# A change to a kernel

A Trainium2 kernel in Tile for eight cores. Each change is traced through the code before it is run; then its result is given, and at the end why.

## The inputs

From the reference program:

~~~python
D_MODEL = 1024
BATCH = 1
SEQ = 256
DEPTH = 2
CTX_LEN = 256
GRID_W = 64
POOL_GROUPS = 4
POOL_WINDOWS = (2, 4, 8, 16)
POOL_GROUP_DIM = 64
POOL_WIDTH = POOL_GROUPS * POOL_GROUP_DIM
NA_HEADS = 4
NA_HEAD_DIM = 64
NA_WIDTH = NA_HEADS * NA_HEAD_DIM
NA_WIN_ROWS = 8
NA_WIN_COLS = 16
NA_QCOLS = 16
NA_KCOLS = NA_QCOLS + NA_WIN_COLS
SGU_GROUPS = 4
SGU_GROUP_DIM = 64
SGU_WIDTH = SGU_GROUPS * SGU_GROUP_DIM
SGU_CHUNK = 128
MLA_HEADS = 4
MLA_Q_RANK = 256
MLA_KV_RANK = 128
MLA_NOPE_DIM = 64
MLA_ROPE_DIM = 32
MLA_V_DIM = 64
MLA_WIDTH = MLA_HEADS * MLA_V_DIM
MLA_SCALE = (MLA_NOPE_DIM + MLA_ROPE_DIM) ** -0.5
ROPE_BASE = 10000.0
ATTN_Q_BLOCK = 128
MIX_WIDTH = POOL_WIDTH + NA_WIDTH + SGU_WIDTH + MLA_WIDTH
IN_A = POOL_WIDTH
IN_B = 3 * NA_WIDTH
IN_C = 2 * SGU_WIDTH
IN_D = MLA_Q_RANK + MLA_KV_RANK + MLA_ROPE_DIM
OFF_B = IN_A
OFF_C = OFF_B + IN_B
OFF_D = OFF_C + IN_C
IN_WIDTH = OFF_D + IN_D
N_EXPERTS = 16
N_EXPERT_GROUPS = 4
TOP_K = 2
D_EXPERT = 256
~~~

The reference program's inputs, by name, type and shape, before any split over the cores:

~~~text
x: bfloat16 [1, 256, 1024]
c: bfloat16 [1, 1024]
ctx: bfloat16 [1, 256, 1024]
c_ctx: bfloat16 [1024]
ada_w: bfloat16 [2, 1024, 6144]
ada_b: bfloat16 [2, 6144]
norm1_g: bfloat16 [2, 1024]
norm2_g: bfloat16 [2, 1024]
w_in: bfloat16 [2, 1024, 1952]
w_out: bfloat16 [2, 1024, 1024]
pool_w: bfloat16 [2, 4, 64, 64]
pool_s: bfloat16 [2, 256]
na_rpb: bfloat16 [2, 4, 15, 31]
sgu_norm_g: bfloat16 [2, 256]
sgu_w: bfloat16 [2, 4, 128, 128]
sgu_b: bfloat16 [2, 4, 128]
mla_q_norm_g: bfloat16 [2, 256]
mla_w_uq: bfloat16 [2, 256, 384]
mla_kv_norm_g: bfloat16 [2, 128]
mla_w_ukv: bfloat16 [2, 128, 512]
router_w: bfloat16 [1024, 16]
router_b: bfloat16 [16]
moe_w_gate: bfloat16 [2, 16, 1024, 256]
moe_w_up: bfloat16 [2, 16, 1024, 256]
moe_w_down: bfloat16 [2, 16, 256, 1024]
final_g: bfloat16 [1024]
~~~

## The kernel

This version passes the check below. Parts that the changes do not touch are left out, as marked.

~~~python
import numpy as np
import ml_dtypes
import concourse.bass as bass
from concourse import mybir
BF = mybir.dt.bfloat16
HF = mybir.dt.float16
F32 = mybir.dt.float32
ACTF = mybir.ActivationFunctionType
ALU = mybir.AluOpType
AX = mybir.AxisListType
G8 = [list(range(8))]
EPS = 1e-6
# ... lines 13 to 66 left out
def kernel(tc, ins, outs):
# ... lines 68 to 79 left out
    V, S, P, T, Y = nc.vector, nc.scalar, nc.gpsimd, nc.tensor, nc.sync
    def act(out, in_, func, **kw):
        return nc.scalar.activation(out=out, in_=in_, func=func, **kw)
    import contextlib
    with contextlib.ExitStack() as es:
# ... lines 85 to 88 left out
        def t_(shape, dt, name, tag=None):
            return sb.tile(shape, dt, name=name, tag=tag) if tag else sb.tile(shape, dt, name=name)
        def w_(shape, dt, name):
            return wk.tile(shape, dt, name=name, tag=name)
# ... lines 93 to 95 left out
        def big(name):
            return pb.tile([128, 512], F32, name=name, tag="big")
        def small(name):
            return pz.tile([128, 512], F32, name=name, tag="small")
# ... lines 100 to 103 left out
        cst = t_([128, 512], BF, "cst")
        xrow = t_([64, 1024], BF, "xrow", tag="xrow")
        ada = [t_([128, 6144], BF, "ada0", tag="ada")]
# ... lines 107 to 112 left out
        idb, flip, mask = cst[:, 0:128], cst[:, 128:256], cst[:, 256:512]
# ... lines 114 to 126 left out
        def load_win_a(l, mid=None):
# ... lines 128 to 137 left out
        def load_win_b(l, mid=None):
# ... lines 139 to 159 left out
        ones = t_([128, 128], BF, "ones")
# ... lines 161 to 170 left out
        V.tensor_copy(out=cT[:], in_=psc[:])
        ce = t_([128, 2], F32, "ce")
        V.tensor_scalar(out=ce[:], in0=cT[:], scalar1=-80.0, scalar2=None, op0=ALU.max)
        act(ce[:], ce[:], ACTF.Exp, scale=-1.0)
        V.tensor_scalar(out=ce[:], in0=ce[:], scalar1=1.0, scalar2=None, op0=ALU.add)
        V.reciprocal(out=ce[:], in_=ce[:])
        sc = t_([128, 2], HF, "sc")
        V.tensor_tensor(out=sc[:], in0=cT[:], in1=ce[:], op=ALU.mult)
        vec = t_([128, 136], F32, "vec")
# ... lines 180 to 182 left out
        class Modulation:
            def __init__(self, l, c0, c1):
                self.l, self.c0, self.c1, self.n = l, c0, c1, c1 - c0
            def partial(self):
                l, c0, n = self.l, self.c0, self.n
                ps = small("psm")
                for o in range(n):
                    T.matmul(ps[:, 2 * o : 2 * o + 2], ada[l][:, 128 * (c0 + o) : 128 * (c0 + o) + 128], sc[:], start=True, stop=True)
                mine = w_([128, 96], F32, "mine")
                V.tensor_copy(out=mine[:, 0 : 2 * n], in_=ps[:, 0 : 2 * n])
                self.every = every = t_([128, 8, 96], F32, f"ev{l}{c0}", tag="ev")[:, :, 0 : 2 * n]
                with tc.collective(replica_groups=G8, shared_outs=[every], sems=1) as cc:
                    (recv,) = cc.sems
                    inc = cc.remote_dma_broadcast_einops(every, mine[:, 0 : 2 * n], remote_sem=recv, repeat="R p f -> S p R f")
                    cc.wait_inc(recv, inc, acquire=[every])
                    sent.append(cc.last_trigger)
            def finish(self):
                l, c0, c1, n = self.l, self.c0, self.c1, self.n
                red = w_([128, 96], F32, "red")
                V.tensor_reduce(out=red[:, 0 : 2 * n], in_=self.every.rearrange("p r c -> p c r"), axis=AX.X, op=ALU.add)
                V.tensor_tensor(
                    out=MOD[l][:, c0:c1, :],
                    in0=red[:, 0 : 2 * n].rearrange("p (m v) -> p m v", v=2),
                    in1=vec[:, 48 * l + c0 : 48 * l + c1].unsqueeze(2).to_broadcast([128, n, 2]),
                    op=ALU.add,
                )
                for which, A, gcol in ((1, A1, 96), (4, A2, 112)):
                    if c0 <= 8 * which < c1:
                        V.scalar_tensor_tensor(out=A[l][:], in0=MOD[l][:, 8 * which : 8 * which + 8, :], scalar=1.0,
                                               in1=vec[:, gcol + 8 * l : gcol + 8 * l + 8].unsqueeze(2).to_broadcast([128, 8, 2]), op0=ALU.add, op1=ALU.mult)
        def modv(l, which, v):
            return MOD[l][:, 8 * which : 8 * which + 8, v]
        mod_a = Modulation(0, 0, 16)
        def bc(ap, n=32):
            return ap.unsqueeze(2).to_broadcast([128, ap.shape[1], n])
        def inv_rms_a(x):
            sq = w_([128, 8, 32], BF, "sq")
            ms = small("ms")
            for hf in range(2):
                act(sq[:, 4 * hf : 4 * hf + 4], x[:, 4 * hf : 4 * hf + 4], ACTF.Square)
                for k in range(4 * hf, 4 * hf + 4):
                    T.matmul(ms[:, 0:32], ones[:], sq[:, k, :], start=(k == 0), stop=(k == 7))
            return ms
        def inv_rms_b(ms):
            lr = w_([128, 32], F32, "lr")
            act(lr[:], ms[:, 0:32], ACTF.Ln, scale=1.0 / 1024, bias=eps[:])
            act(lr[:], lr[:], ACTF.Exp, scale=-0.5)
            return lr[:].unsqueeze(1).to_broadcast([128, 8, 32])
# ... lines 231 to 238 stand in the diff
            def apply(self, out_h, out_f=None):
                t1 = self.t1
                V.tensor_tensor(out=t1[:], in0=t1[:], in1=self.lrb, op=ALU.mult)
                ready = V.tensor_tensor(out=out_h[:], in0=t1[:], in1=bc(self.b), op=ALU.add)
                if out_f is not None:
                    V.tensor_tensor(out=out_f[:], in0=t1[:], in1=bc(self.b), op=ALU.add)
# ... lines 245 to 260 left out
        xT = [t_([128, 8, 32], F32, f"xT{v}") for v in range(2)]
        XN, psx = [], []
        def plain(v):
            psx.append(pz.tile([128, 8, 32], BF, name=f"psx{v}", tag="small"))
            for k in range(8):
                T.transpose(psx[v][:, k, :], xrow[32 * v : 32 * v + 32, 128 * k : 128 * k + 128], idb[32 * v : 32 * v + 32, 32 * v : 32 * v + 32])
            lrb = inv_rms_b(inv_rms_a(psx[v]))
            act(xT[v][:], psx[v][:], ACTF.Copy)
            xb = w_([128, 8, 32], HF, "hb")
            ready.append(V.tensor_tensor(out=xb[:], in0=psx[v][:], in1=lrb, op=ALU.mult))
# ... lines 271 to 273 left out
        mod_a.partial()
        plain(1)
        psv = pz.tile([128, 96 + 40], BF, name="psv", tag="small")
        T.transpose(psv[:, 0:96], vr1[:], idb[0:96, 0:96])
        T.transpose(psv[:, 96:136], vr2[:], idb[0:40, 0:40])
        V.tensor_copy(out=vec[:], in_=psv[:])
# ... lines 280 to 286 stand in the diff
        Y.dma_start(out=u0[:], in_=ins["mla_w_uq"].rearrange("l (j p) c -> p (l j) c", p=128))
        ukv = t_([128, 2, 128], BF, "ukv")
        Y.dma_start(out=ukv[:], in_=ins["mla_w_ukv"].rearrange("l p c -> p l c"))
        rope = t_([128, 384], F32, "rope")
        Y.dma_start(out=rope[64:128], in_=rkq_d[bass.ds(s, 1)].rearrange("a p f -> (a p) f"))
        ropek, ropeq = rope[:, 0:256], rope[:, 256:384]
        BA = []
        def load_bias(l):
            ba = t_([128, 2, 4, 64], BF, f"biasa{l}")
            rp = ins["na_rpb"]
            for qr in range(4):
                base = l * 465 + (7 - qr) * 31 + 15 - 63
                src = bass.AP(rp.tensor if hasattr(rp, "tensor") else rp, base, [[1, 64], [31, 4], [1, 64]])
# ... lines 300 to 306 left out
        def load_ada(l, c0, c1):
            for c in range(c0, c1, 1024):
                paced(Y.dma_start(out=ada[l][:, c : c + 1024], in_=ins["ada_w"][l, :, c : c + 1024]))
        wo, wg, wu, wd = [], [], [], []
# ... lines 311 to 321 left out
        def load_up(l, e, gate=None):
            for t, nm in ((wg[l], "moe_w_gate"), (wu[l], "moe_w_up")):
                for kk in range(0, 8, 4):
                    q = Y.dma_start(out=t[:, e, kk : kk + 4], in_=ins[nm][l, e].rearrange("(k p) f -> p k f", p=128)[:, kk : kk + 4])
                    if gate is not None:
                        after(q, gate)
                        gate = None
# ... lines 329 to 333 left out
        def mid0():
            Y.dma_start(out=cst[:, 128:512], in_=cst_d[:, 128:512])
# ... lines 336 to 343 left out
        Y.dma_start(out=band[:], in_=band_d[bass.ds(pid, 1)].rearrange("a (k p) f -> p (a k) f", p=128))
# ... lines 345 to 347 left out
        Y.dma_start(out=sgub[64:128], in_=ins["sgu_b"].rearrange("l g q -> g l q").to_broadcast([64, 2, 128]))
        load_ada(0, 2048, 6144)
        rw0 = t_([128, 8, 16], BF, "rw0")
        rb0 = t_([64, 16], BF, "rb0")
        load_wo(0)
        Y.dma_start(out=rw0[:], in_=ins["router_w"].rearrange("(k p) e -> p k e", p=128))
        Y.dma_start(out=rb0[:], in_=ins["router_b"][:].unsqueeze(0).to_broadcast([64, 16]))
# ... lines 355 to 363 stand in the diff
            for b in range(4):
                P.tensor_copy(out=uq[:, :, 96 + 8 * b : 104 + 8 * b], in_=u0[:, :, 64 + 8 * (b ^ 1) : 72 + 8 * (b ^ 1)])
        sm = t_([128, 4], F32, "sm")
        wsT = t_([128, 2, 128], BF, "wsT")
        rw = t_([128, 8, 16], F32, "rw")
        rb = t_([64, 16], F32, "rb")
        def small_tables():
            pss_ = pz.tile([128, 4], BF, name="pssm", tag="small")
            T.transpose(pss_[64:128], smb[:], idb[0:4, 0:4])
            V.tensor_copy(out=sm[64:128], in_=pss_[64:128])
            pst = pz.tile([128, 256], BF, name="pst", tag="small")
            for l in range(2):
                T.transpose(pst[:, 128 * l : 128 * l + 128], ws0[:, l], idb)
            V.tensor_copy(out=wsT[:].rearrange("p l q -> p (l q)"), in_=pst[:])
        def make_bias(l):
            bo = t_([128, 256], BF, f"biaso{l}")
            pfl = pb.tile([128, 2, 4, 64], F32, name=f"pfl{l}", tag="big")
            T.matmul(pfl[:].rearrange("p a b c -> p (a b c)"), flip, BA[l][:].rearrange("p a b c -> p (a b c)"), start=True, stop=True)
            for hf in range(2):
                V.tensor_tensor(
                    out=bo[:].rearrange("p (b r z t) -> p z b r t", b=2, r=4, z=2)[:, hf],
                    in0=pfl[:, bass.ds(s, 1), 2 * hf : 2 * hf + 2].rearrange("p a b (r t) -> p (a b) r t", t=16),
                    in1=mask.rearrange("p (b r z t) -> p z b r t", b=2, r=4, z=2)[:, hf], op=ALU.add)
            return bo
        KEY = {}
        def keyset(l):
            KEY[l] = dict(
                kna=w_([64, 512], HF, "kna"), kml=w_([96, 512], HF, "kml"),
                vml=w_([128, 4, 64], HF, "vml"), tok=w_([128, 4, 128], HF, "tok"))
        QRY = {}
        class InProj:
            def __init__(self, l, v, hl):
                self.l, self.v, self.hl = l, v, hl
                self.c = slice(256 * v, 256 * v + 256)
# ... lines 398 to 406 stand in the diff
                for k in range(8):
                    T.matmul(pa[:, 0:256], W4[l][:, k, 256:384], self.nat(k), start=(k == 0), stop=(k == 7))
                self.sqk = w_([128, 256], BF, "sqk")
                act(self.sqk[:], pa[:, 0:256], ACTF.Square)
                self.ckg = w_([128, 256], HF, "ckg")
                if v == 0:
                    act(self.ckg[:], pa[:, 0:256], ACTF.Copy, scale=gqk[:, 4 + l : 5 + l])
                else:
                    V.tensor_scalar(out=self.ckg[:], in0=pa[:, 0:256], scalar1=gqk[:, 4 + l : 5 + l], scalar2=None, op0=ALU.mult)
            def cq(self):
                l = self.l
                hown = self.hown
                self.pc = pc = big("pc")
                for j in range(2):
                    for k in range(8):
                        T.matmul(pc[:, 128 * j : 128 * j + 128], W4[l][:, k, 128 * j : 128 * j + 128], hown[:, k, :], start=(k == 0), stop=(k == 7))
                self.sqq = w_([128, 256], BF, "sqq")
                act(self.sqq[:], pc[:, 0:256], ACTF.Square)
                self.cqg = w_([128, 2, 128], HF, "cqg")
                for j in range(2):
                    V.tensor_scalar(out=self.cqg[:, j], in0=pc[:, 128 * j : 128 * j + 128], scalar1=gqk[:, 2 * l + j : 2 * l + j + 1], scalar2=None, op0=ALU.mult)
            def keys_na(self):
                l, v, K, c = self.l, self.v, self.K, self.c
                pa_ = big("pb_")
                for k in range(8):
                    T.matmul(pa_[:, 256:512], W1[l][:, k, :], self.nat(k), start=(k == 0), stop=(k == 7))
                act(K["kna"][:, c], pa_[0:64, 256:512], ACTF.Copy)
                if v == 0:
                    r1, r2 = (w_([128, 256], F32, "se") for i in range(2))
                    V.tensor_tensor(out=r1[64:96], in0=pa_[64:96, 256:512], in1=ropek[64:96], op=ALU.mult)
# ... lines 437 to 455 left out
            def q_na(self):
                l, hown = self.l, self.hown
                self.pc = pc = big("pd_")
                for k in range(8):
                    T.matmul(pc[:, 256:384], W3[l][:, k, :], hown[:, k, :], start=(k == 0), stop=(k == 7))
                self.qna = w_([64, 128], HF, "qna")
                act(self.qna[:], pc[0:64, 256:384], ACTF.Copy, scale=0.125)
            def q_ml(self):
                l, v, sqq, cqg = self.l, self.v, self.sqq, self.cqg
                pq = small("pq")
                for j in range(2):
                    T.matmul(pq[:, 0:128], ones[:], sqq[:, 128 * j : 128 * j + 128], start=(j == 0), stop=(j == 1))
# ... lines 468 to 470 left out
                act(rq[:], pq[:, 0:128], ACTF.Ln, scale=1.0 / 256, bias=eps[:])
                act(rq[:], rq[:], ACTF.Exp, scale=-0.5, bias=lnm[:])
                self.qml = qml = w_([96, 128], HF, "qml")
                if v == 0:
                    V.tensor_tensor(out=qml[0:64], in0=pq[0:64, 128:256], in1=rq[0:64], op=ALU.mult)
                    rtq = w_([128, 128], F32, "rtq")
                    V.tensor_tensor(out=rtq[64:128], in0=rq[64:128], in1=ropeq[64:128], op=ALU.mult)
                    r3, r4 = w_([128, 128], F32, "r3"), w_([128, 128], F32, "r4")
                    V.tensor_tensor(out=r3[64:96], in0=pq[64:96, 128:256], in1=rtq[64:96], op=ALU.mult)
                    V.tensor_tensor(out=r4[64:96], in0=pq[96:128, 128:256], in1=rtq[96:128], op=ALU.mult)
                    P.tensor_tensor(out=qml[64:96], in0=r3[64:96], in1=r4[64:96], op=ALU.add)
                else:
                    V.tensor_tensor(out=qml[:], in0=pq[0:96, 128:256], in1=rq[0:96], op=ALU.mult)
            def sgu(self):
                l, pc, hown = self.l, self.pc, self.hown
                for k in range(8):
                    T.matmul(pc[:, 384:448], hown[:, k, :], WT[l][:, k, 128:192], start=(k == 0), stop=(k == 7))
                xs = t_([128, 192], F32, f"gx{l}{self.v}", tag=f"gx")
                V.tensor_scalar(out=xs[:], in0=pc[:, 256:448], scalar1=-7.5, scalar2=None, op0=ALU.max)
                self.xs = xs
            def gelu(self, step):
# ... lines 492 to 506 stand in the diff
                    act(sv[:], self.ge[:, 128:192], ACTF.Square, accum_out=ssv[:])
                    act(ssv[:], ssv[:], ACTF.Ln, scale=1.0 / 64, bias=eps[:])
                    act(ssv[:], ssv[:], ACTF.Exp, scale=-0.5)
                if step == 4:
                    self.vg = w_([128, 64], HF, "vg")
                    V.tensor_scalar(out=self.vg[:], in0=self.ge[:, 128:192], scalar1=self.ssv[:], scalar2=None, op0=ALU.mult)
            def tok(self, pool):
                l, v, K = self.l, self.v, self.K
                pk = small("pk")
                n = 128 if pool else 64
                for j in range(2):
                    for k in range(8):
                        T.matmul(pk[:, 128 * j : 128 * j + n], self.nat(k)[:, 128 * j : 128 * j + 128], WT[l][:, k, 0:n], start=(k == 0), stop=(k == 7))
                act(K["tok"][:, 2 * v : 2 * v + 2, 0:n], pk[:, 0:256].rearrange("p (j c) -> p j c", j=2)[:, :, 0:n], ACTF.Copy)
        def st(ap):
            return ap.rearrange("p (r t) -> p r t", t=16)
        class Attend:
            def __init__(self, v, q, kT, vt, bias):
                self.v, self.q, self.kT, self.vt, self.bias = v, q, kT, vt, bias
                self.n, self.c0 = (512, 0) if v == 0 else (256, 256)
            def scores(self, ps):
                self.ps = ps
                q, kT, n, c0 = self.q, self.kT, self.n, self.c0
                if self.bias is not None:
                    T.matmul(ps[:, 0:256], idb, self.bias[:], start=True, stop=False)
                    T.matmul(ps[:, 0:256], q, kT[:, 0:256], start=False, stop=True)
# ... lines 533 to 538 stand in the diff
                act(pr[:, 0:n], ps, ACTF.Exp, bias=nm[:], accum_out=rs[:])
                self.rs = rs
            def diag(self):
                rs = self.rs
                V.reciprocal(out=rs[:], in_=rs[:])
                self.dg = w4_([128, 128], HF, "dg")
                V.tensor_scalar(out=self.dg[:], in0=idb, scalar1=rs[:], scalar2=None, op0=ALU.mult)
            def turn(self):
                n = self.n
                pt = big("psT")
                for j in range(n // 128):
                    T.matmul(pt[:, 128 * j : 128 * j + 128], self.pr[:, 128 * j : 128 * j + 128], self.dg[:], start=True, stop=True)
                self.pts = pts = w_([128, 512], HF, "pts")
                half = n // 2
                act(pts[:, 0:half], pt[:, 0:half], ACTF.Copy)
                V.tensor_copy(out=pts[:, half:n], in_=pt[:, half:n])
            def values(self, dst):
                po = small("po")
                nt = self.n // 128
                for j in range(nt):
                    T.matmul(po[0:64, 0:128], self.vt[:, (self.c0 // 128) + j, 0:64], self.pts[:, 128 * j : 128 * j + 128], start=(j == 0), stop=(j == nt - 1))
                V.tensor_copy(out=dst, in_=st(po[0:64, 0:128]))
        BIAS = {}
        class Mix:
            def __init__(self, l, v, I):
# ... lines 564 to 566 left out
                self.na = Attend(v, I.qna[:], K["kna"], K["tok"], BIAS[l] if v == 0 else None)
                self.mla = Attend(v, I.qml[:], K["kml"], K["vml"], None)
            def dst(self, pair, off):
                return self.ml[off : off + 64, :, pair, :]
            def pool(self):
                l, v, K = self.l, self.v, KEY[self.l]
                self.pd = pd = small("pd")
                for hf in range(2):
                    T.matmul(pd[0:64, 0:128], K["tok"][:, 2 * v + hf, 64:128], band[:, hf, :], start=(hf == 0), stop=(hf == 1))
                self.dT = w_([64, 128], HF, "dT")
                act(self.dT[:], pd[0:64, 0:128], ACTF.Copy)
            def pool2(self):
                l, pd = self.l, self.pd
                T.matmul(pd[64:128, 128:256], poolw[:, l], self.dT[:], start=True, stop=True)
                V.tensor_scalar(out=self.dst(0, 64), in0=st(pd[64:128, 128:256]), scalar1=sm[64:128, l : l + 1], scalar2=None, op0=ALU.mult)
            def gating(self):
                l = self.l
                pm = small("pm")
                T.matmul(pm[64:128, 0:128], self.I.vg[:], wsT[:, l], start=True, stop=True)
                mx = w_([128, 128], F32, "mx")
                V.scalar_tensor_tensor(out=mx[64:128], in0=pm[64:128, 0:128], scalar=sm[64:128, 2 + l : 3 + l], in1=sgub[64:128, l], op0=ALU.mult, op1=ALU.add)
                V.tensor_tensor(out=self.dst(1, 64), in0=st(mx[64:128]), in1=st(self.I.ge[64:128, 0:128]), op=ALU.mult)
# ... lines 589 to 591 left out
                return mr
        def gated_add(x, ps, gate):
            tg = w_([128, 4, 32], F32, "tg")
            V.tensor_tensor(out=tg[:], in0=ps.rearrange("p (m t) -> p m t", t=32), in1=bc(gate), op=ALU.mult)
            V.tensor_tensor(out=x, in0=x, in1=tg[:], op=ALU.add)
# ... lines 597 to 603 stand in the diff
                for hf in range(2):
                    pw = small(f"pwo{hf}")
                    for m in range(4 * hf, 4 * hf + 4):
                        i = 0
                        for hh in range(4):
                            for pair in range(2):
                                T.matmul(pw[:, 32 * (m % 4) : 32 * (m % 4) + 32], wo[l][:, hh, pair, 128 * m : 128 * m + 128], mrv[:, hh, pair], start=(i == 0), stop=(i == 7))
                                i += 1
                    k = slice(4 * hf, 4 * hf + 4)
                    gated_add(xT[v][:, k], pw[:, 0:128], gate[:, k])
# ... lines 614 to 620 stand in the diff
                self.h2f = w_([128, 8, 32], F32, "h2f")
                self.ready = self.norm.apply(h2b, self.h2f)
                return gather_h(h2b, f"2{self.l}{v}", f"hg{v}", STR[v])
            def logits(self, dst):
                pl = small("plg")
                for k in range(8):
                    T.matmul(pl[0:32, 0:16], self.h2f[:, k, :], rw[:, k, :], start=(k == 0), stop=(k == 7))
                V.tensor_scalar(out=dst, in0=pl[0:32, 0:16], scalar1=-87.0, scalar2=None, op0=ALU.max)
        def route(scr, n):
            def g_(shape, name):
                return w_([64] + shape, F32, name)[0:n]
            act(scr, scr, ACTF.Exp, scale=-1.0)
            V.tensor_scalar(out=scr, in0=scr, scalar1=1.0, scalar2=None, op0=ALU.add)
            V.reciprocal(out=scr, in_=scr)
            bs = g_([4, 2, 2], "bs")
            V.tensor_tensor(out=bs.rearrange("p g a b -> p (g a b)"), in0=scr, in1=rb[0:n], op=ALU.add)
# ... lines 637 to 644 left out
            V.tensor_tensor(out=t1, in0=t1, in1=t2, op=ALU.add)
            gm = g_([1], "gm")
            sel = g_([4, 4], "sel")
            V.tensor_tensor(out=sel, in0=bs.rearrange("p g a b -> p g (a b)"), in1=t2.unsqueeze(2).to_broadcast([n, 4, 4]), op=ALU.is_ge)
# ... lines 649 to 652 left out
            V.tensor_tensor(out=sel, in0=sel, in1=t1.unsqueeze(2).to_broadcast([n, 4, 4]), op=ALU.mult)
            V.tensor_reduce(out=gm, in_=self_, axis=AX.X, op=ALU.add)
            V.reciprocal(out=gm, in_=gm)
            V.tensor_scalar(out=self_, in0=self_, scalar1=gm, scalar2=None, op0=ALU.mult)
            dgt = t_([64, 16, 32], HF, f"dgt{n}", tag="dgt")
            for v in range(n // 32):
                r = slice(32 * v, 32 * v + 32)
                V.tensor_tensor(out=dgt[r], in0=self_[r].unsqueeze(2).to_broadcast([32, 16, 32]),
                                in1=idb[r, r].unsqueeze(1).to_broadcast([32, 16, 32]), op=ALU.mult)
            return dgt
        def route_send(dgt, nv):
            gsnd = t_([128, 8, 2, 64], HF, f"gsnd{nv}", tag="gsnd")
            for v in range(nv):
                r = slice(32 * v, 32 * v + 32)
                pg = small("pgb")
                T.matmul(pg[:], ones[r, :], dgt[r].rearrange("p e t -> p (e t)"), start=True, stop=True)
                act(gsnd[:, :, v], pg[:].rearrange("p (r f) -> p r f", r=8), ACTF.Copy)
            grc = t_([128, 8, 2, 64], HF, f"grc{nv}", tag="grc")
            f = 64 * nv
            if nv == 2:
                a2a(grc[:].rearrange("p r v f -> p r (v f)"), gsnd[:].rearrange("p r v f -> p r (v f)"), None)
            else:
                a2a(grc[:, :, 0], gsnd[:, :, 0], None)
            return [grc[:, :, v] for v in range(nv)]
        class Up:
            def __init__(self, l, hal2, e, hid):
                self.l, self.h, self.e, self.hid = l, hal2, e, hid
            def mm(self, w, name, ps=None, fs=range(2)):
                ps = big(name) if ps is None else ps
                for f in fs:
# ... lines 683 to 690 stand in the diff
                act(se[:], se[:], ACTF.Exp, scale=-1.0, bias=c40[:])
                act(se[:], se[:], ACTF.Ln, bias=1.0)
                self.sg = w_([128, 512], BF, "sg")
                act(self.sg[:], se[:], ACTF.Exp, scale=-1.0)
            def up(self, fs=range(2)):
                self.U = self.mm(wu[self.l], "pu_", None if 0 in fs else self.U, fs)
            def mul(self):
# ... lines 698 to 703 stand in the diff
                V.tensor_tensor(out=q, in0=q, in1=grc[:, :, 32 * e : 32 * e + 32].unsqueeze(1).to_broadcast([128, 2, 8, 32]), op=ALU.mult)
        def moe_down(l, v, hid, mid=None):
            ys = [t_([128, 8, 4, 32], BF, f"ys{i}_{l}{v}", tag=f"ys{i}") for i in range(2)]
            yr = [t_([128, 8, 128], BF, f"yr{i}_{l}{v}", tag=f"yr{i}") for i in range(2)]
            with tc.collective(replica_groups=G8, shared_outs=[yr[0][:], yr[1][:]], sems=2, stream=STR[v]) as cc:
                for half in range(2):
                    for mp in range(2):
                        py2 = big("py2")
                        for mi in range(2):
                            m = 4 * half + 2 * mp + mi
                            for j in range(4):
                                T.matmul(py2[:, 256 * mi : 256 * mi + 256], wd[l][:, j // 2, j % 2, 128 * m : 128 * m + 128], hid[:, j, :], start=(j == 0), stop=(j == 3))
                        dsty = ys[half][:, :, 2 * mp : 2 * mp + 2, :].rearrange("p r m t -> p m r t")
                        srcy = py2[:].rearrange("p (m r t) -> p m r t", m=2, t=32)
                        if mp == 0:
                            act(dsty, srcy, ACTF.Copy)
                        else:
                            V.tensor_copy(out=dsty, in_=srcy)
                    inc = cc.remote_dma_broadcast_einops(yr[half][:], ys[half][:].rearrange("p r m t -> p r (m t)"), remote_sem=cc.sems[half], rearrange="R p S f -> S p R f")
                    cc.wait_inc(cc.sems[half], inc, acquire=[yr[half][:]])
# ... lines 724 to 732 stand in the diff
                k = slice(4 * half, 4 * half + 4)
                gated_add(xT[v][:, k], pys[:, 0:128], gate[:, k])
        def modulated(v):
            hl = t_([128, 8, 8, 32], HF, f"h1_0{v}", tag=f"h1{v}")
            for k in range(8):
                d = hl[:, k].rearrange("p r t -> p (r t)")
                x_ = XN[v][:, k].rearrange("p r t -> p (r t)")
                if k in (1, 4, 6):
                    act(d, x_, ACTF.Identity, scale=A1[0][:, k, v : v + 1], bias=MOD[0][:, k, v : v + 1])
# ... lines 742 to 747 stand in the diff
        i0 = InProj(0, 0, modulated(0))
        i0.ckv()
# ... lines 750 to 834 stand in the diff
        load_bias(1)
        for i in load_win_a(1):
            paced(i)
        load_win_b(1)
        load_wo(1)
        o1.logits(scr[32:64])
        dgt = route(scr[:], 64)
        u1_.mul()
        v0_ = Up(0, hal1, 0, hid1)
        v1_ = Up(0, hal1, 1, hid1)
        v0_.gate()
# ... lines 846 to 867 stand in the diff
        hb = w_([128, 8, 32], HF, "hb")
        n0.apply(hb)
        H0 = gather_h(hb, "10", "h10", "lat")
        resid(0, 1, yr1)
        n1 = Norm(xT[1], A1[1][:, :, 1], modv(1, 0, 1))
        n1.stats()
# ... lines 874 to 880 left out
        i0 = InProj(1, 0, H0)
        i1 = InProj(1, 1, H1)
        i0.ckv()
        i0.halve()
        i0.cq()
        i0.keys_na()
# ... lines 887 to 951 stand in the diff
        fin = t_([64, 1024], BF, "fin", tag="xrow")[0:32]
        act(fin[:, 0:512], po[0][0:32], ACTF.Copy, scale=fr[:])
        V.tensor_scalar(out=fin[:, 512:1024], in0=po[1][0:32], scalar1=fr[:], scalar2=None, op0=ALU.mult)
        fall = [t_([128, (12, 8)[i], 512], BF, f"fall{i}", tag=("ada", "wd")[i])[0:32, 0:8] for i in range(2)]
        with tc.collective(replica_groups=G8, shared_outs=fall, sems=2, stream="lat") as cc:
# ... lines 957 to 962 left out
~~~

## The check

Each version is built for the chip and then run in the instruction-level simulator with its race detector on. The run must end, and the outputs must be finite and agree with the reference within bounds. A version can fail by a data race, a semaphore race, a deadlock, NaN or inf, wrong values, a read of memory that it has not written, or a refusal by the build. The simulator fills memory that was never written with NaN and refuses most reads of bytes that still belong to an earlier tile. Tile gives a tile its slot at its first write; tiles of one tag take their slots in the order in which the code first writes them, while other ready work may be reordered; a deadlock over slots is found when the kernel is built. The race detector takes semaphore waits and drains, with what follows from them, as order. Queue order serves between TensorE's matmuls and transposes, except in the row-tile case below; on another engine it does not order a compute instruction's write after an earlier compute instruction's read, whatever the distance. It also counts as data races, when nothing orders them, two engines on one PSUM bank and 32-partition quadrant, reads included; two matmuls from different row tiles of one tiling mode into one bank and quadrant; and two Pool instructions in which different Q7 cores both read or both write the same 16 partitions, the cores being counted from each operand's start partition. A wait on an engine's compute instruction covers its earlier compute instructions. Most reads of SBUF or PSUM bytes last written under another tensor's name are refused, padding included.

## Change 1, to the kernel above

~~~diff
--- before.py
+++ after.py
@@ -231,8 +231,10 @@
         class Norm:
             def __init__(self, x, a, b):
                 self.x, self.a, self.b = x, a, b
-            def stats(self):
+            def stats(self, mid=None):
                 self.ms = inv_rms_a(self.x)
+                if mid is not None:
+                    mid()
                 self.t1 = w_([128, 8, 32], F32, "t1")
                 V.tensor_tensor(out=self.t1[:], in0=self.x[:], in1=bc(self.a), op=ALU.mult)
                 self.lrb = inv_rms_b(self.ms)
@@ -280,7 +282,6 @@
         psmb = pz.tile([128, 6], BF, name="psgb", tag="small")
         T.transpose(psmb[:], g_r[:], idb[0:6, 0:6])
         gqk = t_([128, 6], F32, "gqk")
-        V.tensor_copy(out=gqk[:], in_=psmb[:])
         after(win_a[1], ready[0])
         after(win_a[2], ready[1])
         u0 = t_([128, 4, 96], BF, "uq0")
@@ -355,9 +356,10 @@
         moe_tiles(0)
         load_up(0, 0)
         mod_a.finish()
-        pfill = small("fill")
-        for _ in range(6):
-            T.matmul(pfill[:], ones[:], ada[0][:, 0:512], start=True, stop=True)
+        def warm(n):
+            pfill = small("fill")
+            for _ in range(n):
+                T.matmul(pfill[:], ones[:], cst[:], start=True, stop=True)
         uq = t_([128, 4, 128], BF, "uq")
         def query_tables():
             P.tensor_copy(out=uq[:, :, 0:96], in_=u0[:])
@@ -398,9 +400,9 @@
                 self.K = KEY[l]
             def nat(self, k):
                 return self.hl[:, k].rearrange("p r t -> p (r t)")
-            def halve(self):
+            def halve(self, eng=V):
                 self.hown = hown = w_([128, 8, 128], HF, "hown")
-                V.tensor_copy(out=hown[:].rearrange("p k (r t) -> p k r t", t=16), in_=self.hl[:, :, :, bass.ds(s * 16, 16)])
+                eng.tensor_copy(out=hown[:].rearrange("p k (r t) -> p k r t", t=16), in_=self.hl[:, :, :, bass.ds(s * 16, 16)])
             def ckv(self):
                 l, v = self.l, self.v
                 self.pa = pa = big("pa")
@@ -492,15 +494,16 @@
                 if step == 0:
                     z, xs = t_([128, 192], F32, f"gz{self.l}{self.v}", tag="gz"), self.xs
                     self.z, self.ge = z, w_([128, 192], F32, "ge")
-                    V.scalar_tensor_tensor(out=z[:], in0=xs[:], scalar=0.044715, in1=xs[:], op0=ALU.mult, op1=ALU.mult)
-                    V.scalar_tensor_tensor(out=z[:], in0=z[:], scalar=1.0, in1=xs[:], op0=ALU.add, op1=ALU.mult)
+                    P.tensor_tensor(out=z[:], in0=xs[:], in1=xs[:], op=ALU.mult)
+                    P.tensor_scalar(out=z[:], in0=z[:], scalar1=0.044715, scalar2=1.0, op0=ALU.mult, op1=ALU.add)
+                    P.tensor_tensor(out=z[:], in0=z[:], in1=xs[:], op=ALU.mult)
                 if step == 1:
                     z = self.z
                     act(z[:], z[:], ACTF.Exp, scale=-1.5957691216057308)
                     act(z[:], z[:], ACTF.Ln, bias=1.0)
                     act(z[:], z[:], ACTF.Exp, scale=-1.0)
                 if step == 2:
-                    V.tensor_tensor(out=self.ge[:], in0=self.xs[:], in1=self.z[:], op=ALU.mult)
+                    P.tensor_tensor(out=self.ge[:], in0=self.xs[:], in1=self.z[:], op=ALU.mult)
                 if step == 3:
                     sv, self.ssv = w_([128, 64], F32, "sv"), w_([128, 1], F32, "ssv")
                     ssv = self.ssv
@@ -533,6 +536,9 @@
                     T.matmul(ps[:, 256:512], q, kT[:, 256:512], start=True, stop=True)
                 else:
                     T.matmul(ps, q, kT[:, c0 : c0 + n], start=True, stop=True)
+                self.softmax(ps)
+            def softmax(self, ps):
+                n = self.n
                 nm, rs = w4_([128, 1], F32, "nm"), w4_([128, 1], F32, "rs")
                 V.tensor_reduce(out=nm[:], in_=ps, axis=AX.X, op=ALU.max, negate=True)
                 self.pr = pr = w4_([128, 512], HF, "pr")
@@ -597,7 +603,7 @@
         class Owner:
             def __init__(self, l, v, mr):
                 self.l, self.v, self.mr = l, v, mr
-            def project(self, mid=None):
+            def project(self, mid=None, mid2=None):
                 l, v = self.l, self.v
                 mrv = self.mr[:].rearrange("p (s h) a t -> p h a s t", s=2)
                 gate = modv(l, 2, v)
@@ -614,7 +620,7 @@
                 if mid is not None:
                     mid()
                 self.norm = Norm(xT[v], A2[l][:, :, v], modv(l, 3, v))
-                self.norm.stats()
+                self.norm.stats(mid2)
             def send(self):
                 v = self.v
                 h2b = w_([128, 8, 32], HF, "h2b")
@@ -683,8 +689,8 @@
                     for k in range(8):
                         T.matmul(ps[:, 256 * f : 256 * f + 256], w[:, self.e, k, 128 * f : 128 * f + 128], self.h[:, k].rearrange("p r t -> p (r t)"), start=(k == 0), stop=(k == 7))
                 return ps
-            def gate(self):
-                self.G = self.mm(wg[self.l], "pg")
+            def gate(self, fs=range(2)):
+                self.G = self.mm(wg[self.l], "pg", None if 0 in fs else self.G, fs)
             def silu(self):
                 se = w_([128, 512], F32, "sil")
                 act(se[:], self.G[:], ACTF.Relu, bias=c40[:])
@@ -698,6 +704,15 @@
                 V.tensor_tensor(out=self.sg[:], in0=self.G[:], in1=self.sg[:], op=ALU.mult)
                 e = self.e
                 V.tensor_tensor(out=self.hid[:, 2 * e : 2 * e + 2, :].rearrange("p f t -> p (f t)"), in0=self.U[:], in1=self.sg[:], op=ALU.mult)
+            def mul_g(self):
+                V.tensor_tensor(out=self.sg[:], in0=self.G[:], in1=self.sg[:], op=ALU.mult)
+            def weigh_g(self, grc):
+                e = self.e
+                q = self.sg[:].rearrange("p (f r t) -> p f r t", f=2, t=32)
+                V.tensor_tensor(out=q, in0=q, in1=grc[:, :, 32 * e : 32 * e + 32].unsqueeze(1).to_broadcast([128, 2, 8, 32]), op=ALU.mult)
+            def mul_u(self, fs=range(2)):
+                e, a, b = self.e, 256 * fs[0], 256 * fs[-1] + 256
+                V.tensor_tensor(out=self.hid[:, 2 * e + fs[0] : 2 * e + fs[-1] + 1, :].rearrange("p f t -> p (f t)"), in0=self.U[:, a:b], in1=self.sg[:, a:b], op=ALU.mult)
             def weigh(self, grc):
                 e = self.e
                 q = self.hid[:, 2 * e : 2 * e + 2, :].rearrange("p f (r t) -> p f r t", t=32)
@@ -724,9 +739,9 @@
                     if half == 0 and mid is not None:
                         mid()
             return yr
-        def resid(l, v, yr):
+        def resid(l, v, yr, halves=range(2)):
             gate = modv(l, 5, v)
-            for half in range(2):
+            for half in halves:
                 pys = small("pys")
                 for r in range(8):
                     T.matmul(pys[:, 0:128], idb, yr[half][:, r, :], start=(r == 0), stop=(r == 7))
@@ -742,6 +757,10 @@
                 else:
                     V.tensor_scalar(out=d, in0=x_, scalar1=A1[0][:, k, v : v + 1], scalar2=MOD[0][:, k, v : v + 1], op0=ALU.mult, op1=ALU.add)
             return hl
+        def final_diag():
+            dG = t_([128, 8, 128], BF, "dG", tag="w1_0")
+            P.tensor_tensor(out=dG[:], in0=idb.unsqueeze(1).to_broadcast([128, 8, 128]), in1=vec[:, 128:136].unsqueeze(2).to_broadcast([128, 8, 128]), op=ALU.mult)
+            return dG
         def hid_(l, v):
             return w_([128, 4, 256], BF, "hid")
         keyset(0)
@@ -750,85 +769,92 @@
         i0.halve()
         rope_cols(0)
         query_tables()
+        V.tensor_copy(out=gqk[:], in_=psmb[:])
+        i1 = InProj(0, 1, modulated(1))
+        i1.halve(P)
         i0.cq()
-        i1 = InProj(0, 1, modulated(1))
         i0.keys_na()
         i1.ckv()
         i0.keys_ml()
         i0.q_ml()
         i1.keys_na()
+        BIAS[0] = make_bias(0)
         i0.q_na()
+        i0.sgu()
+        i0.gelu(0)
         i1.keys_ml()
-        BIAS[0] = make_bias(0)
+        i0.gelu(1)
+        i0.gelu(2)
         m0 = Mix(0, 0, i0)
         m0.na.scores(big("psS")[:])
-        i0.sgu()
         m0.mla.scores(big("psS")[:])
+        i1.cq()
+        i0.gelu(3)
+        i0.gelu(4)
         i0.tok(True)
         m0.na.diag()
-        i0.gelu(0)
-        i0.gelu(1)
+        m0.mla.diag()
+        m0.na.turn()
         i1.tok(True)
-        m0.na.turn()
-        m0.mla.diag()
         m0.mla.turn()
+        mod_b = Modulation(0, 16, 48)
+        mod_b.partial()
         small_tables()
         m0.pool()
-        i0.gelu(2)
-        i0.gelu(3)
         m0.na.values(m0.dst(0, 0))
-        i0.gelu(4)
-        mod_b = Modulation(0, 16, 48)
-        mod_b.partial()
+        m0.gating()
+        m0.pool2()
         m0.mla.values(m0.dst(1, 0))
-        m0.pool2()
-        m0.gating()
         mr0 = m0.send()
-        i1.halve()
-        i1.cq()
         i1.q_ml()
+        i1.q_na()
+        i1.sgu()
         mod_b.finish()
+        i1.gelu(0)
+        i1.gelu(1)
+        i1.gelu(2)
         o0 = Owner(0, 0, mr0)
-        o0.project(i1.q_na)
+        m1 = Mix(0, 1, i1)
+        psc_ = [big("psS"), big("psS")]
+        def ctx_scores():
+            T.matmul(psc_[0][:, 0:256], m1.mla.q, m1.mla.kT[:, 256:512], start=True, stop=True)
+            T.matmul(psc_[1][:, 0:256], m1.na.q, m1.na.kT[:, 256:512], start=True, stop=True)
+        o0.project(ctx_scores, lambda: warm(2))
         hal0 = o0.send()
         load_up(0, 1, o0.ready)
         load_down(0)
-        m1 = Mix(0, 1, i1)
-        m1.mla.scores(big("psS")[:, 0:256])
-        m1.na.scores(big("psS")[:, 0:256])
-        i1.sgu()
-        i1.gelu(0)
-        i1.gelu(1)
+        m1.mla.softmax(psc_[0][:, 0:256])
+        m1.na.softmax(psc_[1][:, 0:256])
+        i1.gelu(3)
+        i1.gelu(4)
         m1.mla.diag()
         m1.na.diag()
         V.tensor_copy(out=rw[:], in_=rw0[:])
         V.tensor_copy(out=rb[:], in_=rb0[:])
         scr = w_([64, 16], F32, "scr")
-        i1.gelu(2)
-        i1.gelu(3)
-        i1.gelu(4)
+        warm(2)
         m1.mla.turn()
         m1.na.turn()
         m1.pool()
-        o0.logits(scr[0:32])
         hid0, hid1 = hid_(0, 0), hid_(0, 1)
         u0_ = Up(0, hal0, 0, hid0)
         u1_ = Up(0, hal0, 1, hid0)
-        u0_.gate()
+        u0_.gate((0,))
         m1.mla.values(m1.dst(1, 0))
         m1.pool2()
         m1.gating()
         m1.na.values(m1.dst(0, 0))
         mr1 = m1.send()
+        u0_.gate((1,))
         u0_.silu()
+        o0.logits(scr[0:32])
         u0_.up()
-        u1_.gate()
         u0_.mul()
         o1 = Owner(0, 1, mr1)
-        o1.project(lambda: u1_.up((0,)))
+        o1.project(lambda: u1_.gate((0,)), lambda: u1_.gate((1,)))
         hal1 = o1.send()
-        u1_.up((1,))
         u1_.silu()
+        u1_.up()
         ada.append(t_([128, 6144], BF, "ada1", tag="ada"))
         load_ada(1, 0, 6144)
         after(bulk[-6], o1.ready)
@@ -846,22 +872,22 @@
         v0_.silu()
         v0_.up()
         gr = route_send(dgt, 2)
+        v1_.gate()
         v0_.mul()
+        v1_.silu()
+        v1_.up()
+        v1_.mul()
         mod_c = Modulation(1, 0, 48)
         mod_c.partial()
-        v1_.gate()
-        v1_.silu()
-        v1_.up()
-        BIAS[1] = make_bias(1)
         u0_.weigh(gr[0])
         u1_.weigh(gr[0])
         yr0 = moe_down(0, 0, hid0)
-        v1_.mul()
         v0_.weigh(gr[1])
         v1_.weigh(gr[1])
         rope_cols(1)
         keyset(1)
         mod_c.finish()
+        BIAS[1] = make_bias(1)
         yr1 = moe_down(0, 1, hid1, lambda: resid(0, 0, yr0))
         n0 = Norm(xT[0], A1[1][:, :, 0], modv(1, 0, 0))
         n0.stats()
@@ -887,65 +913,75 @@
         i0.keys_ml()
         i0.q_ml()
         i0.q_na()
+        i0.sgu()
+        i0.gelu(0)
+        i0.tok(True)
         i1.ckv()
         i1.keys_na()
+        i0.gelu(1)
+        i0.gelu(2)
         i1.keys_ml()
         m0 = Mix(1, 0, i0)
         m0.na.scores(big("psS")[:])
-        i0.sgu()
         m0.mla.scores(big("psS")[:])
-        i0.tok(True)
+        i0.gelu(3)
+        i0.gelu(4)
+        i1.tok(False)
         m0.na.diag()
-        i0.gelu(0)
-        i0.gelu(1)
-        i1.tok(False)
+        m0.mla.diag()
         m0.na.turn()
-        m0.mla.diag()
+        m0.pool()
         m0.mla.turn()
-        m0.pool()
-        i0.gelu(2)
-        i0.gelu(3)
         m0.na.values(m0.dst(0, 0))
-        i0.gelu(4)
+        m0.gating()
+        m0.pool2()
         m0.mla.values(m0.dst(1, 0))
-        m0.pool2()
-        m0.gating()
         mr0 = m0.send()
+        dG = final_diag()
         o0 = Owner(1, 0, mr0)
-        o0.project()
+        o0.project(None, lambda: warm(5))
         hal0 = o0.send()
         scr = w_([64, 16], F32, "scr")
         o0.logits(scr[0:32])
+        warm(2)
         dgt = route(scr[0:32], 32)
         hid0 = hid_(1, 0)
         u0_ = Up(1, hal0, 0, hid0)
         u1_ = Up(1, hal0, 1, hid0)
         u0_.gate()
         u0_.silu()
-        u0_.up()
-        gr = route_send(dgt, 1)
-        u0_.mul()
         u1_.gate()
         u1_.silu()
-        u1_.up()
-        u0_.weigh(gr[0])
-        u1_.mul()
-        u1_.weigh(gr[0])
+        gr = route_send(dgt, 1)
+        u0_.mul_g()
+        u0_.up()
+        u1_.up((0,))
+        u1_.up((1,))
+        u1_.mul_g()
+        u0_.weigh_g(gr[0])
+        u0_.mul_u()
+        u1_.weigh_g(gr[0])
+        u1_.mul_u((0,))
+        u1_.mul_u((1,))
         yr0 = moe_down(1, 0, hid0)
-        resid(1, 0, yr0)
-        x = xT[0]
+        gate = modv(1, 5, 0)
         sq = w_([128, 8, 32], BF, "sq")
         tf = w_([128, 8, 32], HF, "tf")
+        ms = small("msf")
+        po = [big("pof") for _ in range(2)]
         for hf in range(2):
             k = slice(4 * hf, 4 * hf + 4)
-            act(sq[:, k], x[:, k], ACTF.Square)
-            V.tensor_tensor(out=tf[:, k], in0=x[:, k], in1=bc(vec[:, 128 + 4 * hf : 132 + 4 * hf]), op=ALU.mult)
-        ms = small("msf")
-        po = [big("pof") for _ in range(2)]
-        for k in range(8):
-            T.matmul(ms[0:32, 0:1], sq[:, k, :], ones[:, 0:1], start=(k == 0), stop=(k == 7))
-        for k in range(8):
-            T.matmul(po[k // 4][0:32, 128 * (k % 4) : 128 * (k % 4) + 128], tf[:, k, :], idb, start=True, stop=True)
+            pys = small("pys")
+            for r in range(8):
+                T.matmul(pys[:, 0:128], idb, yr0[hf][:, r, :], start=(r == 0), stop=(r == 7))
+            tg = w_([128, 4, 32], F32, "tg")
+            V.tensor_tensor(out=tg[:], in0=pys[:, 0:128].rearrange("p (m t) -> p m t", t=32), in1=bc(gate[:, k]), op=ALU.mult)
+            V.tensor_tensor(out=tf[:, k], in0=xT[0][:, k], in1=tg[:], op=ALU.add)
+            act(sq[:, k], tf[:, k], ACTF.Square)
+            for j in range(4 * hf, 4 * hf + 4):
+                T.matmul(po[hf][0:32, 128 * (j % 4) : 128 * (j % 4) + 128], tf[:, j, :], dG[:, j], start=True, stop=True)
+            for j in range(4 * hf, 4 * hf + 4):
+                T.matmul(ms[0:32, 0:1], sq[:, j, :], ones[:, 0:1], start=(j == 0), stop=(j == 7))
         fr = w_([32, 1], F32, "fr")
         act(fr[:], ms[0:32, 0:1], ACTF.Ln, scale=1.0 / 1024, bias=eps[0:32])
         act(fr[:], fr[:], ACTF.Exp, scale=-0.5)
~~~

### Trace

1. Hunks in diff order.
 - `Norm.stats` gains `mid`, called between `inv_rms_a` and the write of `t1`.
 - `V.tensor_copy(out=gqk[:], in_=psmb[:])` leaves the setup code. `psmb` is a "small" PSUM tile; `gqk` is `[128, 6]` F32.
 - The `pfill` block over `ada[0]` becomes `warm(n)` over `cst[:]`, tag "small".
 - `halve` takes an engine.
 - `gelu` steps 0 and 2 move to Pool (`xs`, `z`, `ge`).
 - `scores` is split into `scores` and `softmax`.
 - `project` gains `mid2`.
 - `gate` takes `fs`; `mul_g`, `weigh_g`, `mul_u` are new.
 - `resid` takes `halves`.
 - `final_diag` makes `dG` under tag "w1_0".
 - The layer 0 schedule is reordered; the gqk copy reappears after `query_tables()`, and `ctx_scores` holds two "big" tiles.
 - The layer 1 schedule is reordered, and the tail computes residual, squares and output turn per half.

2. `stats(mid)`. `ms` is a "small" tile. With `mid = lambda: warm(2)`, one further "small" tile is written while `ms` waits for `Ln`. The `ms` matmuls are issued already and its reader `act(lr[:], ms[:, 0:32], ...)` does not depend on `pfill`. If the slots run out, `pfill` itself has no reader and frees after its own matmuls. No cycle follows from these lines.

3. The gqk move. The only printed writer of `gqk` is `V.tensor_copy(out=gqk[:], in_=psmb[:])`. Who reads it? Two places: `ckv`, with `scale=gqk[:, 4 + l : 5 + l]` for v = 0 or `scalar1=gqk[:, 4 + l : 5 + l]` for v = 1; and `cq`, with `scalar1=gqk[:, 2 * l + j : 2 * l + j + 1]`. The new position in the schedule is
 `i0 = InProj(0, 0, modulated(0))`, `i0.ckv()`, `i0.halve()`, `rope_cols(0)`, `query_tables()`, `V.tensor_copy(out=gqk...)`.
 For the `cq` readers the copy stands first, so columns 0 and 1 are written in time.

4. Does `i0.ckv()` really stand before the copy? The hunk header `-742,6` covers old lines 742 to 747 and the next hunk starts at old line 750 with `i0.halve()`. Lines 748 and 749 are printed unchanged as `i0 = InProj(0, 0, modulated(0))` and `i0.ckv()`. So the call precedes the copy in program order.

5. What does `i0.ckv()` execute? l = 0, v = 0: eight matmuls into `pa[:, 0:256]`, `act(self.sqk[:], ..., ACTF.Square)`, then `act(self.ckg[:], pa[:, 0:256], ACTF.Copy, scale=gqk[:, 4:5])`. This is an immediate call, not a closure deferred until later. The scale is a `[128, 1]` per-partition pointer operand, which the Trainium skill describes as an operand fetched by the ACTIVATE, so bytes of `gqk` are truly read. Column 4 is written only by the copy issued afterwards.

6. Could scheduling rescue it? Dependencies are tracked in the order the code traces. At the time of the activation `gqk` has no writer, so no read-after-write edge exists; the later copy gets a write-after-read edge behind the activation. Reordering of ready work cannot move the copy ahead of that reader. A tile gets its slot at its first write, so at the read `gqk` has neither slot contents nor a writer. In the earlier code the copy at old line 283 stood far before line 749 and supplied the edge. This is a read of never-written memory on every schedule.

7. `warm` reads `cst[:]`: columns 0:128 hold `idb`, used by earlier transposes, and 128:512 come from `mid0`'s `Y.dma_start(out=cst[:, 128:512], ...)`. The call site of `mid0` is left out. `warm` first runs in `o0.project`, after `make_bias(0)` has read `flip` and `mask`, which cover exactly 128:512. Those bytes are therefore needed earlier by existing code too.

8. Pool operands. `halve(P)` reads `hl` in SBUF and writes `hown`; `gelu` uses `xs`, `z`, `ge`, all `[128, 192]` F32 in SBUF. None touches PSUM, which Pool cannot reach. All start at partition 0, so each Q7 core stays on its own 16 partitions between neighbouring Pool instructions. `P.tensor_scalar` computes 0.044715·xs² + 1 and the next multiply gives xs·(1 + 0.044715·xs²), equal to the old two instructions.

9. `sgu` needs `self.pc` from `q_na`: columns 256:384 from `W3`, 384:448 from `WT`; `xs` reads 256:448. For i1 the order is `cq`, `q_ml`, `q_na`, `sgu`, so `pc` is the "pd_" tile by then. `cq`'s own values were already copied to `cqg`.

10. `ctx_scores` writes `psc_[0][:, 0:256]` and `psc_[1][:, 0:256]` from inside `project`; `softmax(psc_[0][:, 0:256])` reads the same columns afterwards. `softmax` never reads `self.ps`, whose assignment is skipped. The bank count of tag "big" is left out, so slot pressure cannot be totalled.

11. `gate((0,))` then `gate((1,))`: the first makes a new "pg" tile, the second reuses `self.G` for columns 256:512. The second group's start clears bits of the bank after the first group has finished; data stay. `u1_.up((0,))`, `up((1,))` work likewise. `mul_u((1,))` takes `hid[:, 2e+1 : 2e+2]` with columns 256:512, matching widths of 256.

12. Tail. `dG` is idb times `vec[:, 128:136]`, so `tf[:, j]` times `dG[:, j]` gives the gained transpose. `sq` squares the new residual. `ms` accumulates k = 0 to 7 in its own bank, start only at 0, while `po` and `pys` lie in other tiles. `dG` takes tag "w1_0"; the loads behind that tag are left out. Its last printed use as `W1[0]` would be layer 0's `keys_na`, well before.

13. Weighing. Steps 7 to 12 show nothing certain on the printed lines. Step 6 is certain: the first context-key activation of layer 0 takes its scale from `gqk[:, 4:5]`, whose only writer comes later. The rule on unwritten memory should meet this before NaN could reach an output; NaN or a build complaint about the writerless tile are the lesser alternatives.

Verdict before the run: it reads memory that it has not written, or goes out of bounds (chance of passing: 4 in 100).

### Result

The version read memory that it had not written, or went out of bounds.

~~~text
concourse.bass_interp.WorkerFailure: Worker process crashed during simulation: 1 (exit code 1), 2 (exit code 1), 3 (exit code 1), 4 (exit code 1), 5 (exit code 1), 6 (exit code 1), 7 (exit code 1), 8 (exit code 1)
Worker 1 raised RuntimeError: Attempt to read data for sbuf tensor gqk_268 (id: 41) accessed memory that's uninitialized
(The other workers' errors are in this exception's `raised`, and on stderr.)
~~~

## Trying a fix

Step 6 found it: `gqk_268` is the tile `gqk`, and all eight workers crashed; worker 1's error names its uninitialized read in `i0.ckv()`. The repair must write all six columns before that call; placing the copy after `modulated(0)` keeps it out of setup, as intended.

~~~diff
--- before.py
+++ after.py
@@ -766,9 +766,9 @@
         keyset(0)
         i0 = InProj(0, 0, modulated(0))
+        V.tensor_copy(out=gqk[:], in_=psmb[:])
         i0.ckv()
         i0.halve()
         rope_cols(0)
         query_tables()
-        V.tensor_copy(out=gqk[:], in_=psmb[:])
         i1 = InProj(0, 1, modulated(1))
         i1.halve(P)
~~~

The copy now precedes `ckv` and `cq`, so every reader gets an edge from it. `psmb` is released earlier than in the failing version, so no new slot pressure comes. What may have been hidden is a Pool hazard: `q_ml` adds at start partition 64, while `halve(P)` and `gelu` use all partitions from 0, with other Q7 cores on 64 to 95 and no printed wait between. Chance of passing: 58 in 100.

The patched version passed the check.

The run confirms that the copy's place was the fault; the patched version was not run on a chip. The patch cures it and keeps the rest of change 1. It gives up only the copy's late place on the Vector queue; the setup code would serve too.

"names its uninitialized read in `i0.ckv()`": the error names only the tensor. "must write all six columns before that call": `ckv` reads column 4 there. The feared Pool hazard was not reported.

## Why change 1 failed

The rule that decides the case comes from the check: most reads of memory that nothing has written are refused, an activation's read of its scale operand among them. Tile takes dependencies in the order the code traces, so a write placed later can only be ordered behind the read. Before the change the copy in the setup code stood ahead of every printed reader.

A chip would be harmed too (not run): the Trainium skill's ScalarE page has scale applied to every element, so whatever bytes lay there would scale the `ckg` of layer 0 and v = 0.

The trace in hindsight. The forecast was right, and by the real cause. Steps 4 to 6 decided it, and they hold.

Two sentences elsewhere are false.

Step 8 says that each Q7 core stays on its own 16 partitions between neighbouring Pool instructions. That holds among the operands it lists, which start at partition 0. But `i0.q_ml()` stands between `i1.halve(P)` and `i0.gelu(0)`, and for v = 0 it issues a Pool add on `qml[64:96]`, whose cores are counted from partition 64. Different cores therefore serve the same partitions there, and the step does not weigh what orders those instructions. The check reported no race on them in the patched version; the printed lines do not show what orders them.

Step 13 calls the reader the first context-key activation. It belongs to `i0`, with v = 0, while `ctx_scores` uses `m1`, with v = 1.

Column counts hold: with l = 0, `cq` reads columns 0 and 1 and `ckv` column 4. Steps 2, 10 and 12 rested partly on left-out pool sizes and the loads behind tag "w1_0", and step 7 on the left-out call of `mid0`. Since the patched version differs from the failing one only in the copy's place, those doubts, the Pool `gelu`, the split `gate` and the tail close as far as the check goes. The trace named no second fault.

To carry over. When a change moves a tile's only write later in a Tile kernel, list every reader of that tile and confirm that each call which issues one still comes after the write, including calls printed as unchanged context between hunks.
